# A change to a kernel

A Trainium2 kernel in Tile. Each change is traced through the code before it is run; then its result is given, and at the end why.

## The inputs

From the reference program:

~~~python
D_MODEL = 1024
BATCH = 1
SEQ = 1024
DEPTH = 2
CTX_LEN = 256
GRID_W = 64
BLOCK = 128
WINDOW = 128
ROPE_BASE = 10000.0
NORM_EPS = 1e-6
NEG_INF = -1e30
F32 = jnp.float32
MIX_W = D_MODEL
RW_HEAD = 64
RW_W = MIX_W // 4
RW_HEADS = RW_W // RW_HEAD
RW_DECAY_LORA = 32
RW_ICLR_LORA = 32
RW_GATE_LORA = 64
RW_GN_EPS = 64e-5
DF_W = MIX_W // 4
DF_HEADS = 4
DF_V = DF_W // DF_HEADS
DF_QK = DF_V // 2
GQ_W = MIX_W - RW_W - DF_W
GQ_HEAD = 64
GQ_HEADS = GQ_W // GQ_HEAD
GQ_KV = 2
GQ_GROUP = GQ_HEADS // GQ_KV
D_FF = ((8 * D_MODEL // 3 + 127) // 128) * 128
IN_SIZES = (RW_W, RW_W, RW_W, RW_GATE_LORA, 2 * RW_DECAY_LORA, 2 * RW_ICLR_LORA,
            DF_HEADS * 2 * DF_QK, DF_HEADS * 2 * DF_QK, DF_W,
            GQ_HEADS * GQ_HEAD, GQ_KV * GQ_HEAD, GQ_KV * GQ_HEAD)
IN_W = sum(IN_SIZES)
kernel_name = 'hybrid_rwkv7_diffattn_swa_prefix_dit'
_first_inputs = setup_inputs
_narrow_inputs = setup_inputs
~~~

The reference program's inputs, by name, type and shape:

~~~text
x: float32 [1, 1024, 1024]
c: float32 [1, 1024]
ctx: float32 [1, 256, 1024]
c_ctx: float32 [1024]
ada_w: float32 [2, 1024, 6144]
ada_b: float32 [2, 6144]
norm_g: float32 [2, 4, 1024]
w_in: float32 [2, 1024, 2496]
w_out: float32 [2, 1024, 1024]
rw_conv: float32 [2, 3, 768]
rw_w0: float32 [2, 2, 256]
rw_w_up: float32 [2, 2, 32, 256]
rw_a0: float32 [2, 2, 256]
rw_a_up: float32 [2, 2, 32, 256]
rw_g_up: float32 [2, 64, 256]
rw_k_k: float32 [2, 256]
rw_k_a: float32 [2, 256]
rw_r_k: float32 [2, 4, 64]
rw_ln_g: float32 [2, 256]
rw_ln_b: float32 [2, 256]
df_lambda: float32 [2, 4, 32]
df_norm_g: float32 [2, 64]
gq_sink: float32 [2, 8]
ff_w_gate: float32 [2, 1024, 2816]
ff_w_up: float32 [2, 1024, 2816]
ff_w_down: float32 [2, 2816, 1024]
ff_conv_w: float32 [2, 3, 2816]
ff_conv_b: float32 [2, 2816]
~~~

## The kernel

This version passes the check below. Parts that the changes do not touch are left out, as marked.

~~~python
import itertools
import math
from contextlib import ExitStack
import numpy as np
import concourse.bass as bass
import concourse.tile as tile
from concourse import mybir
from concourse._compat import with_exitstack
F32 = mybir.dt.float32
F32R = mybir.dt.float32r
BF16 = mybir.dt.bfloat16
I32 = mybir.dt.int32
AF = mybir.ActivationFunctionType
ALU = mybir.AluOpType
AX = mybir.AxisListType
PSUM = bass.MemoryType.PSUM
# ... lines 17 to 29 left out
DEPTH = 2
IB = 1
QR = 'sync'
QA = 'sync'
QN = 'sync'
QI = 'gpsimd'
SA = (6, 4)
SB = (7, 7)
LAG = 2
VT = ((), (1,3))
YB = 2
QB = 1
PKB = 12
SHARE = 1.0
# ... lines 44 to 50 stand in the diff
ABF = 8
NLO = "vp"
QF = "sync"
OPX = (1, 3, 5, 7)
# ... lines 55 to 61 stand in the diff
OPB = 1, 3, 3
ED = "p"
EX = "v"
EY = "v"
EZ = "p"
ES = "p"
EM = "v"
E1 = "p"
E2 = "v"
E3 = "p"
E4 = "v"
HB = 2
MRB = "od"
UFB = "ds"
ODB = 1
XB = 2
RRB = 2
PCP = ()
GRAM = 2
ADB = 0
# ... lines 82 to 91 stand in the diff
RB = 3
UB = 2
DF_HEADS = 4
DF_SCALE = 32 ** -0.5
LN2 = math.log(2.0)
GQ_SCALE = 64 ** -0.5
def host_consts():
    f = np.float32
    out = {}
    out["k_ident"] = np.eye(128, dtype=f)
    s = np.arange(64)
    strict = (s[:, None] < s[None, :]).astype(f)
# ... lines 104 to 114 left out
    same = (t[:, None] // 64) == (t[None, :] // 64)
# ... lines 116 to 124 left out
    sg = np.ones((128, 1), f)
# ... lines 126 to 130 left out
    out["k_band"] = band.reshape(128, 384)
# ... lines 132 to 135 left out
    tok = np.arange(1024)
    pos = np.stack([tok // 64, tok % 64], -1).astype(f)
    for nm, dim in (("df", 32), ("gq", 64)):
# ... lines 139 to 144 left out
        out[f"k_rope_{nm}"] = np.ascontiguousarray(
# ... lines 146 to 148 left out
class K:
    def __init__(self, ctx, tc, a, out, stop=None):
# ... lines 151 to 153 left out
        self.cp = ec(tc.tile_pool(name="const", bufs=1))
# ... lines 155 to 159 left out
    def nm(self, p):
        self.uid += 1
        return f"{p}{self.uid}"
    def sbuf(self, name, tags=(), side="left"):
        es = ExitStack()
        p = es.enter_context(self.tc.tile_pool(name=name, bufs=1, reuse_waits="tile", side=side))
        for t in tags:
            self.pools[t] = p
            es.callback(self.pools.pop, t)
        if not tags:
            self.mp = p
        return es
    def psum(self, name, banks, side="left"):
        es = ExitStack()
        self.pp = p = es.enter_context(self.tc.tile_pool(name=name, bufs=1, space=PSUM, reuse_waits="tile", side=side))
        for n, (t, k) in banks.items():
            self.banks[n] = (p, t, k)
            es.callback(self.banks.pop, n, None)
        return es
    def al(self, tag, shape, bufs=1, dt=F32, n=None):
        return self.pools.get(tag, self.mp).tile(shape, dt, tag=tag, bufs=bufs, name=self.nm(n or tag))
    def sm(self, shape, tag, bufs=2, dt=F32):
        return self.sp.tile(shape, dt, tag=tag, bufs=bufs, name=self.nm(tag))
    def bk(self, n):
        pool, tag, bufs = self.banks[n if n in self.banks else None]
        return pool.tile([128, 512], F32, tag=tag, bufs=bufs, name=self.nm(n))
    def dram(self, shape, n):
        return self.dp.tile(shape, F32, name=n, tag=n)
    def load(self, out, in_, q=None):
        (q or self.nc.sync).dma_start(out=out, in_=in_)
    def rsqrt(self, y, ss, scale, eps, n, op1=ALU.add, tag="n"):
# ... lines 191 to 195 left out
        v.tensor_scalar(out=t, in0=ss, scalar1=scale, scalar2=eps, op0=ALU.mult, op1=op1)
# ... lines 197 to 199 left out
        for _ in range(3):
# ... lines 201 to 209 left out
    def split(self, hi, lo, src, eh, el):
        nc = self.nc
        if eh == "a":
            nc.scalar.activation(hi, src, AF.Copy)
        elif eh == "v":
            nc.vector.tensor_copy(hi, src)
        else:
            nc.gpsimd.tensor_copy(hi, src)
        e = nc.vector if el == "v" else nc.gpsimd
        e.tensor_tensor(out=lo, in0=src, in1=hi, op=ALU.subtract)
    def mm3(self, out, lh, ll, rh, rl, first, last):
        mm = self.nc.tensor.matmul
        mm(out, lh, rh, start=first, stop=False)
        mm(out, lh, rl, start=False, stop=False)
        mm(out, ll, rh, start=False, stop=last)
    def consts(self):
        nc, a = self.nc, self.a
        self.ident = self.cp.tile([128, 128], F32, name="ident", tag="ident")
# ... lines 228 to 233 left out
        self.scr_gk = self.dram([2, 192, T], "scr_gk")
# ... lines 235 to 244 left out
        nc.scalar.activation(t, r, AF.Tanh, scale=0.5)
# ... lines 246 to 248 left out
        nc.tensor.transpose(ps[:, :16], t, self.ident[:16, :16])
        self.sT = self.cp.tile([128, 8, 2], F32, name="sT", tag="sT")
        nc.vector.tensor_copy(self.sT.rearrange("p k s -> p s k"), ps[:, :16].rearrange("p (s k) -> p s k", s=2))
    def ada(self, l, chunks, bufs):
        nc, a = self.nc, self.a
        for j in chunks:
            ps = self.bk("ada")
            c = slice(j * 256, j * 256 + 256)
# ... lines 257 to 271 left out
            for q in range(4):
                r = slice(32 * q, 32 * q + 2)
# ... lines 274 to 279 left out
    def ada_first(self):
        nc, a = self.nc, self.a
        rows = self.al("xj", [128, 128], 1, n="brow")[:24]
# ... lines 283 to 285 left out
        nc.tensor.transpose(pt[:, :24], rows, self.ident[:24, :24])
# ... lines 287 to 289 left out
        for j in range(4):
# ... lines 291 to 297 left out
            nc.scalar.activation(m, ps[0:2], AF.Copy)
            for k in range(4):
                c = 4 * j + k
                nc.tensor.transpose(pt[:, 2 * c:2 * c + 2], m[:, 128 * k:128 * k + 128], self.ident[:2, :2])
        m = self.sm([128, 40], "modm", 2)
        mv = m[:, 0:32].rearrange("p (s i k) -> p s i k", s=2, i=2)
        nc.vector.tensor_tensor(out=m[:, 0:32].rearrange("p (s j) -> p s j", s=2), in0=pt[:, :32].rearrange("p (j s) -> p s j", s=2),
                                in1=b[:, 0:16].unsqueeze(1).broadcast_to([128, 2, 16]), op=ALU.add)
        A = self.sm([128, 2, 8], "modA", 2)
        nc.vector.scalar_tensor_tensor(out=A, in0=mv[:, :, 1], scalar=1.0, in1=b[:, 16:24].unsqueeze(1).broadcast_to([128, 2, 8]),
                                       op0=ALU.add, op1=ALU.mult)
        return A, mv[:, :, 0]
    def modT(self, l, part):
# ... lines 311 to 317 left out
        nc.tensor.transpose(ps[:, :40], r, self.ident[:40, :40])
        m = self.sm([128, 40], "modm", 2)
        nc.vector.tensor_copy(m, ps[:, :40])
        A = self.sm([128, 2, 8], "modA", 2)
        mv = m[:, 0:32].rearrange("p (s i k) -> p s i k", s=2, i=2)
        nc.vector.scalar_tensor_tensor(
            out=A, in0=mv[:, :, 1], scalar=1.0, in1=m[:, 32:40].unsqueeze(1).broadcast_to([128, 2, 8]),
            op0=ALU.add, op1=ALU.mult)
        return A, mv[:, :, 0]
    def params(self, l):
# ... lines 328 to 337 left out
        nc.tensor.transpose(ps[:, :116], r, self.ident[:116, :116])
# ... lines 339 to 364 left out
        for t in self.Rb:
            nc.gpsimd.memset(t, 0.0)
        self.lnp = c("lnp", [128, 2, 256])
        self.load(self.lnp[:, 0], a["rw_ln_g"][l].partition_broadcast(128))
        self.load(self.lnp[:, 1], a["rw_ln_b"][l].partition_broadcast(128))
        self.gup = c("gup", [64, 256])
        self.load(self.gup, a["rw_g_up"][l])
    def at_params(self, l):
        nc, a = self.nc, self.a
        self.dng = self.sm([128, 64], "dng", 1)
        self.load(self.dng, a["df_norm_g"][l].partition_broadcast(128))
# ... lines 376 to 382 stand in the diff
        nc.vector.tensor_tensor(out=lp, in0=lv[:, 0:4:2], in1=lv[:, 1:4:2], op=ALU.mult)
        ls = self.sm([128, 4], "ls", 1)
        nc.vector.tensor_reduce(out=ls[:, 0:2], in_=lp, axis=AX.X, op=ALU.add)
        nc.scalar.activation(ls[:, 0:2], ls[:, 0:2], AF.Exp)
        li = 0.8 - 0.6 * math.exp(-0.3 * l)
        nc.vector.tensor_tensor(out=ls[:, 2:3], in0=ls[:, 1:2], in1=ls[:, 0:1], op=ALU.subtract)
        nc.vector.tensor_scalar(out=ls[:, 3:4], in0=ls[:, 2:3], scalar1=-li, scalar2=None, op0=ALU.add)
        self.nlam = ls[:, 3:4]
        nc.vector.tensor_scalar(out=self.dng, in0=self.dng, scalar1=1.0 - li, scalar2=None, op0=ALU.mult)
    def mask(self, tag, r):
        m = self.al(tag, [128, 4])
# ... lines 394 to 402 stand in the diff
            if t < NCTX:
                return self.a["ctx"][0, t * 128:(t + 1) * 128, :]
            return self.a["x"][0, (t - NCTX) * 128:(t - NCTX + 1) * 128, :]
        return self.scr_x[i][t * 128:(t + 1) * 128, :]
    def norm_hT(self, *args, **kw):
        K.together(self.norm_steps(*args, **kw))
    def norm_rows(self, src, tiles):
        nc = self.nc
        n = len(tiles)
        ss = self.sm([128, 4], "nss", 2)
        rs = self.sm([128, 4], "nrs", 2)
        xs = []
        for i, t in enumerate(tiles):
            x = self.al("x", [128, D], self.xb)
            self.load(x, self.xsrc(src, t))
            if self.rs is None:
                j = self.al("xj", [128, D], 1, BF16)
                nc.scalar.activation(j, x, AF.Square, accum_out=ss[:, i:i + 1])
            xs.append(x)
# ... lines 422 to 428 left out
    def norm_steps(self, src, tiles, A, SH, dst, one=None, hb=HB):
# ... lines 430 to 434 left out
        for k in range(KD):
            ps = self.bk("hTp")
            for i in range(n):
                nc.tensor.transpose(ps[:, i * 128:(i + 1) * 128], xs[i][:, k * 128:(k + 1) * 128], self.ident)
            p = ps[:, :w] if one is None else ps[:, one:one + 1]
            h = self.al("h", [128, 384], hb)[:, :w if one is None else 1]
            nc.scalar.activation(h, p, AF.Identity, scale=A[:, s, k:k + 1], bias=SH[:, s, k:k + 1])
            hi, lo = dst(k)
            self.split(hi, lo, h, "v", NLO[k % 2])
            yield
    GROUPS = (((2, 3, 4), (0, 1)), ((5, 6, 7), (8, 9)))
    def load_hT(self, *args):
        h = []
        K.together(self.load_steps(h, *args))
        return h
    def load_steps(self, h, src, g, half, A, SH):
        tiles = self.GROUPS[g][half]
        n = 128 * len(tiles)
        w = n
        h += [self.al("hB" if half else f"hA{g}", [128, 2, w], 8, F32R) for _ in range(KD)]
        yield from self.norm_steps(src, tiles, A, SH, lambda k: (h[k][:, 0], h[k][:, 1]))
    def wchunk(self, l, cols):
# ... lines 457 to 459 left out
        K.together(self.wsteps(out, l, cols, w2))
        return out
    def wsteps(self, out, l, cols, slots):
        for k in range(KD):
# ... lines 464 to 468 left out
            self.split(hi[:, :w], lo[:, :w], r[:, :w], "a", "v" if k % 2 else "p")
            out.append((hi, lo))
            yield
    def fm_proj(self, W, o, m, evac, g, halves):
        for i in halves:
# ... lines 474 to 478 left out
            evac(ps[:m, :n], slice(t0, t0 + n))
    def rw_proj(self, W, o, j, g, halves):
        def evac(ps, tok):
            st = self.al("stg", [128, 384], 4)[:, :tok.stop - tok.start]
            self.nc.scalar.activation(st, ps, AF.Copy)
            self.load(self.scr_raw[j][:, tok], st)
        self.fm_proj(W, o, 128, evac, g, halves)
    def rw_lora(self, W, o_gd, o_wd, g, halves):
        nc = self.nc
        def egd(ps, tok):
            st = self.al("stg", [128, 384], 4)[:64, :tok.stop - tok.start]
            nc.scalar.activation(st, ps, AF.Tanh, scale=0.5)
            nc.gpsimd.tensor_scalar(out=st, in0=st, scalar1=1.0, scalar2=0.5, op0=ALU.add, op1=ALU.mult)
            self.load(self.scr_sg[:, tok], st)
        def ewa(ps, tok):
            st = self.al("stg", [128, 384], 4)[:, :tok.stop - tok.start]
            nc.scalar.activation(st[0:64], ps[0:64], AF.Tanh)
            nc.vector.tensor_copy(st[64:128], ps[64:128])
            self.load(self.scr_wa[:, tok], st)
        self.fm_proj(W, o_wd, 128, ewa, g, (1, 0))
        self.fm_proj(W, o_gd, 64, egd, g, halves)
    def tm_proj(self, W, i, j, w):
        ps = self.bk("tm")
        c = slice(j * 128, j * 128 + 128)
# ... lines 503 to 505 left out
    def rope(self, dst, ps, tab, g, dim):
# ... lines 507 to 511 left out
        nc.vector.tensor_tensor(out=t1[:, :w].rearrange("p (g d) -> p g d", g=g), in0=pv,
                                in1=tab[:, 0:dim].unsqueeze(1).broadcast_to([128, g, dim]), op=ALU.mult)
# ... lines 514 to 517 left out
        for h in range(2):
            nc.vector.tensor_tensor(out=o5[:, :, :, h], in0=p5[:, :, :, 1 - h],
                                    in1=s4[:, :, h].unsqueeze(1).broadcast_to([128, g, 2, hf]), op=ALU.mult)
        nc.gpsimd.tensor_tensor(out=dst, in0=t1[:, :w], in1=t2[:, :w], op=ALU.add)
    def parts(self, x, src, n, w, d, scale=1.0):
# ... lines 523 to 525 left out
        if scale != 1.0:
            nc.vector.tensor_scalar(out=sv, in0=sv, scalar1=scale, scalar2=None, op0=ALU.mult)
        nc.scalar.activation(xv[:, :, 0], sv, AF.Copy)
# ... lines 529 to 532 left out
        for i0 in range(0, n, 4):
# ... lines 534 to 544 left out
    def attn_proj(self, l, g, W0=None, done=None):
# ... lines 546 to 548 left out
        for base, cols in self.ATTN:
            W = W0 if W0 and base == 0 else self.wchunk(l, cols)
            for i, j, t in [(i, j, t) for i in range(2) for j, t in enumerate(self.GROUPS[g][i])]:
# ... lines 552 to 554 left out
                tok = slice(t * 128, t * 128 + 128)
# ... lines 556 to 600 left out
    def in_rwkv(self, l, g):
        last = l == DEPTH - 1
        hv = (0,) if last and g == 0 else (1, 0)
        W = self.wchunk(l, [(512, 448)])
# ... lines 605 to 607 left out
        W = self.wchunk(l, [(0, 512)])
# ... lines 609 to 627 left out
    def in_first(self, l, src, done):
        A, SH = self.mod
# ... lines 630 to 638 left out
        for _ in self.attn_proj(l, 0, self.W0, done):
# ... lines 640 to 672 left out
        two = lambda: [[[None] * 5 for _ in range(2)] for _ in range(2)]
# ... lines 674 to 677 left out
    def rw_prep(self, st, ct, pr, last, x=""):
        nc = self.nc
        v, wc = st["v"][ct], st["wc"]
        vv, gp, act, mm = nc.vector, nc.gpsimd, nc.scalar, nc.tensor.matmul
# ... lines 682 to 688 left out
        sl = slice(c0, c0 + 256)
# ... lines 690 to 695 left out
        act.activation(sq, k, AF.Square, scale=kkw)
# ... lines 697 to 705 left out
        vv.tensor_tensor(out=th, in0=pw.rearrange("p (i d c) -> p i d c", i=2, d=2),
                         in1=w0c.unsqueeze(1).broadcast_to([128, 2, 2, 128]), op=ALU.add)
        act.activation(th, th, AF.Tanh, scale=0.5)
        yield
        thh = tmp([128, 2, 2, 128], "thh", F32R)
        act.activation(thh, th, AF.Copy, bias=1.0)
        thl = tmp([128, 2, 2, 128], "thl", F32R)
        vv.scalar_tensor_tensor(out=thl, in0=th, scalar=1.0, in1=thh, op0=ALU.add, op1=ALU.subtract)
# ... lines 714 to 719 left out
        vv.scalar_tensor_tensor(out=kk, in0=k, scalar=kkw, in1=ps[:, :256], op0=ALU.mult, op1=ALU.mult)
# ... lines 721 to 723 left out
        for d in range(2):
            mm(pa[:, d * 256:d * 256 + 256], self.lora[64:128, d * 256 + ct * 128:d * 256 + ct * 128 + 128], wa[64:128],
               start=True, stop=True)
            act.activation(ta[:, d], pa[:, d * 256:d * 256 + 256], AF.Tanh, scale=0.5,
                           bias=ph[:, 2 * d + ct:2 * d + ct + 1])
        kb2 = k.unsqueeze(1).broadcast_to([128, 2, 256])
        kd = tmp([128, 2, 256], "kd")
        act.activation(kd, ta, AF.Identity, scale=ph[:, 4 + ct:5 + ct], bias=ph[:, 6 + ct:7 + ct])
        vv.tensor_tensor(out=kd, in0=kd, in1=kb2, op=ALU.mult)
        vv.scalar_tensor_tensor(out=ta, in0=ta, scalar=1.0, in1=kk.unsqueeze(1).broadcast_to([128, 2, 256]),
                                op0=ALU.add, op1=ALU.mult)
# ... lines 735 to 768 left out
        gp.tensor_tensor(out=bs, in0=kd[:, 0], in1=kd[:, 1], op=ALU.add)
        vv.scalar_tensor_tensor(out=bs, in0=bs, scalar=rkw, in1=r, op0=ALU.mult, op1=ALU.mult)
# ... lines 771 to 778 left out
    def rw_system(self, st, ct, b, p0):
        nc = self.nc
        dst = self.scr_n[b].rearrange("(s d c h z i j) -> c d z i h s j", d=2, c=2, h=2, z=2, i=32, j=32)
        for h in range(2):
            ps = self.bk("sys")
            hp = slice(64 * h, 64 * h + 64)
# ... lines 785 to 798 left out
        vv = nc.vector if INV[self.l][b] == "v" else nc.gpsimd
# ... lines 800 to 820 left out
    def rw_gram(self, st, s):
        nc = self.nc
        mm, vv = nc.tensor.matmul, nc.vector
# ... lines 824 to 827 left out
        for d in range(2):
            c = self.chunk(d, s)
            for ct in range(2):
                x = (2 * d + ct) * 128
                for h in range(2):
                    hp = slice(64 * h, 64 * h + 64)
# ... lines 834 to 875 left out
    def rw_step(self, st, s, last):
        nc = self.nc
        mm, vv, act = nc.tensor.matmul, nc.vector, nc.scalar
# ... lines 879 to 883 left out
        if R is not None:
            if s < 19:
                Rw = self.al("Rw", [128, 4, 64], 1)
                for h in range(2):
                    hp = slice(64 * h, 64 * h + 64)
# ... lines 889 to 911 left out
        if s < 19:
            pr = self.bk("y")
            for ct, d, x in CD:
                for h in range(2):
                    hc = slice(d * 128 + 64 * h, d * 128 + 64 * h + 64)
                    mm(pr[64 * h:64 * h + 64, x + 64 * h:x + 64 * h + 64], kv[:, ct, hc], kv[:, ct, 256 + hc.start:256 + hc.stop], start=True, stop=True)
            Rn = st["R"] = self.Rb[s % len(self.Rb)]
            for h in range(2):
                hp = slice(64 * h, 64 * h + 64)
# ... lines 921 to 943 left out
    def rw_readout(self, st, tiles, tag="rt", bufs=6, end=False):
        nc = self.nc
        vv, gp, act, mm = nc.vector, nc.vector if end else nc.gpsimd, nc.scalar, nc.tensor.matmul
        tmp = lambda sh, n, dt=F32: self.al(tag, sh, bufs, dt, n)
        sl = slice(tiles[0], tiles[1] + 1, tiles[1] - tiles[0])
# ... lines 949 to 954 left out
        gp.tensor_tensor(out=xm, in0=xm, in1=x1, op=ALU.add)
        x8 = xm.rearrange("p t (a v) -> p (t a) v", v=64)
        bc = lambda ap, n: ap.unsqueeze(2).broadcast_to([128, n, 64])
        vv.tensor_reduce(out=m, in_=x8, axis=AX.X, op=ALU.add)
        vv.tensor_scalar(out=m, in0=m, scalar1=1.0 / 64, scalar2=None, op0=ALU.mult)
        gp.tensor_tensor(out=x8, in0=x8, in1=bc(m, 8), op=ALU.subtract)
# ... lines 961 to 963 left out
        vv.tensor_reduce(out=vs, in_=sq, axis=AX.X, op=ALU.add)
        self.rsqrt(rs, vs, 1.0 / 64, GEPS, 8, tag="g")
        yield
        gp.tensor_tensor(out=x8, in0=x8, in1=bc(rs, 8), op=ALU.mult)
# ... lines 968 to 978 left out
        gp.tensor_tensor(out=x8, in0=x8, in1=bv.rearrange("p t a v -> p (t a) v"), op=ALU.add)
# ... lines 980 to 983 left out
        vv.tensor_tensor(out=xm, in0=pg.rearrange("p (t c) -> p t c", t=2), in1=xm, op=ALU.mult)
# ... lines 985 to 994 left out
    def together(*gs):
        gs = list(gs)
# ... lines 997 to 1002 left out
    def beside(*gs):
        gs = list(gs)
# ... lines 1005 to 1059 left out
    def cast(self, out, in_):
        self.nc.gpsimd.dma_start(out=out, in_=in_)
    def ones(self, k, r):
        self.nc.gpsimd.memset(k[r:r + 8].bitcast(F32), 1.0)
    def max_rows(self, q, r, nm, n, mask, bank="mT"):
        nc = self.nc
        ms = self.al("ms", [128, 8], 3, F32R)
        if n < 4:
            nc.gpsimd.memset(ms.bitcast(F32), 0.0)
        nc.vector.tensor_copy(ms[:, 0:n], nm)
        nc.vector.tensor_tensor(out=ms[:, 4:4 + n], in0=nm, in1=ms[:, 0:n], op=ALU.subtract)
        ps = self.bk(bank)
        nc.tensor.matmul(ps[r:r + 8, 0:128], ms.bitcast(F32), self.ident, start=True, stop=True)
        nc.vector.tensor_tensor(out=q[r:r + 8].rearrange("p (b t) -> p b t", b=n),
                                in0=ps[r:r + 8, 0:128].unsqueeze(1).broadcast_to([8, n, 128]),
                                in1=mask[r:r + 8, 0:n].unsqueeze(2).broadcast_to([8, n, 128]), op=ALU.mult)
    def unflip(self, o, n, d, tag, bank="yT"):
        nc = self.nc
        s = self.al(tag, [65, 512], 1, n="oT")[:d]
        nc.scalar.activation(s[:, :n * 128], o[0:d, :n * 128], AF.Copy)
        ps = self.bk(bank)
        for i in range(n):
            nc.tensor.transpose(ps[:, i * d:i * d + d], s[:, i * 128:i * 128 + 128], self.ident[0:d, 0:d])
        return ps[:, :n * d].rearrange("p (t d) -> p t d", t=n)
# ... lines 1084 to 1106 left out
    def blend(*gs):
        gs = [[0.0, i, t, g] for i, (g, t) in enumerate(gs)]
# ... lines 1109 to 1127 left out
    def neg_log(self, y, L, n):
# ... lines 1129 to 1133 left out
        for _ in range(3):
            self.nc.scalar.activation(e, y, AF.Exp)
            v.tensor_tensor(out=e, in0=e, in1=L, op=ALU.mult)
            v.scalar_tensor_tensor(out=y, in0=y, scalar=1.0, in1=e, op0=ALU.add, op1=ALU.subtract)
    def df_units(self, l, late):
        nc = self.nc
        vv, act, gp, mm = nc.vector, nc.scalar, nc.gpsimd, nc.tensor.matmul
        last = l == DEPTH - 1
        units = {}
        groups = [(2, 4), (6, 4)] if last else [(0, 2), (2, 4), (6, 4)]
        for hd in range(DF_HEADS):
            hs = {}
            def head(hd=hd, hs=hs):
                self.flush(late, 0)
                k = self.al("ks", [128, 2, T], 1, F32R)
                self.cast(k[0:96], self.scr_df[1, hd].rearrange("m r t -> r m t"))
                self.ones(k, 96)
                hs["K"] = [k[:, m] for m in range(2)]
                hs["v"] = self.al("vh", [128, NT, 64], VHB)
                self.load(hs["v"], self.scr_v[hd].rearrange("(t p) d -> p t d", p=128))
            def finish(o, t0, nt, hd=hd):
# ... lines 1155 to 1157 left out
                gp.tensor_tensor(out=sq, in0=y, in1=y, op=ALU.mult)
                ss, rs = self.al("dss", [128, 4], 2)[:, :nt], self.al("drs", [128, 4], 2)[:, :nt]
                vv.tensor_reduce(out=ss, in_=sq, axis=AX.X, op=ALU.add)
                self.rsqrt(rs, ss, 1.0 / 64, NEPS, nt, tag="d")
                gp.tensor_tensor(out=sq, in0=y, in1=rs.unsqueeze(2).broadcast_to([128, nt, 64]), op=ALU.mult)
                gp.tensor_tensor(out=sq, in0=sq, in1=self.dng.unsqueeze(1).broadcast_to([128, nt, 64]), op=ALU.mult)
                self.load(self.scr_y[t0 * 128:(t0 + nt) * 128, 256 + hd * 64:320 + hd * 64].rearrange("(t p) d -> p t d", p=128), sq)
            for gi, (t0, nt) in enumerate(groups):
                nk = 2 if t0 < NCTX else NT
                us = {}
                def scores(t0=t0, nt=nt, nk=nk, us=us, hs=hs, first=gi == 0, head=head, hd=hd):
# ... lines 1169 to 1171 left out
                    tok = slice(t0 * 128, (t0 + nt) * 128)
                    q = self.al("qs", [128, 2, 512], QSB, F32R)
                    self.cast(q[0:96, :, :nt * 128], self.scr_df[0, hd, :, :, tok].rearrange("m r t -> r m t"))
                    us["q"] = [q[:, m, :nt * 128] for m in range(2)]
                    nc_ = 3 if nk > 2 else 1
                    nm, L = (self.al(n, [128, nc_, 2, nt], 3) for n in ("dnm", "dL"))
                    K2 = hs["K"]
                    def chunk(c, m, i, s):
                        act.activation(s, s, AF.Exp, bias=nm[:, c, m, i:i + 1],
                                       accum_out=L[:, c, m, i:i + 1])
                    for b in range(0, nt, 2):
                        for m in range(2):
                            s = self.bk("ds")
                            for i in range(2):
                                mm(s[:, i * 256:i * 256 + 256], us["q"][m][0:96, (b + i) * 128:(b + i) * 128 + 128], K2[m][0:96, 0:256],
                                   start=True, stop=True)
                            vv.tensor_reduce(out=nm[:, 0, m, b:b + 2], in_=s.rearrange("p (i k) -> p i k", i=2), axis=AX.X,
                                             op=ALU.max, negate=True)
# ... lines 1190 to 1194 left out
                        for i in range(b, b + 2):
                            for m in range(2):
                                for c in range(2):
                                    s = self.bk("ds")
                                    mm(s, us["q"][m][0:96, i * 128:i * 128 + 128], K2[m][0:96, 256 + 512 * c:768 + 512 * c],
                                       start=True, stop=True)
                                    vv.tensor_reduce(out=nm[:, 1 + c, m, i:i + 1], in_=s, axis=AX.X, op=ALU.max, negate=True)
# ... lines 1202 to 1204 left out
                    rows, tot = f(nm[:, 0]), f(L[:, 0])
                    if nc_ > 1:
                        rows, tot = (f(self.al(n, [128, 2, nt], 3)) for n in ("dmn", "dtot"))
                        f4 = lambda t: t.rearrange("p c m b -> p c (m b)")
                        vv.tensor_tensor(out=rows, in0=f(nm[:, 0]), in1=f(nm[:, 1]), op=ALU.min)
                        vv.tensor_tensor(out=rows, in0=rows, in1=f(nm[:, 2]), op=ALU.min)
                        vv.tensor_tensor(out=f4(nm), in0=rows.unsqueeze(1).broadcast_to([128, 3, 2 * nt]), in1=f4(nm), op=ALU.subtract)
                        act.activation(nm, nm, AF.Exp)
                        vv.tensor_tensor(out=L, in0=L, in1=nm, op=ALU.mult)
                        vv.tensor_tensor(out=tot, in0=f(L[:, 0]), in1=f(L[:, 1]), op=ALU.add)
                        vv.tensor_tensor(out=tot, in0=tot, in1=f(L[:, 2]), op=ALU.add)
# ... lines 1216 to 1218 left out
                    for m in range(2):
                        self.max_rows(us["q"][m], 96, rows[:, m * nt:m * nt + nt], nt, self.mask8d, MRB)
                    yield 0.5
                def values(t0=t0, nt=nt, nk=nk, us=us, hs=hs, finish=finish):
                    w = nt * 128
                    v = hs["v"]
                    o = self.bk("od")
                    pair = []
                    def result():
                        s = self.al("doT", [128, 512], 1)[:, :w]
                        act.activation(s, o[:, :w], AF.Copy)
                        u = self.bk(UFB)
                        for i in range(nt):
                            mm(u[:, i * 64:i * 64 + 64], s[:, i * 128:i * 128 + 128], self.fold, start=True, stop=True)
                        finish(u[:, :nt * 64].rearrange("p (t d) -> p t d", t=nt), t0, nt)
                    for j in range(nk):
                        p = self.al("p", [128, 2, 512], PTB)
                        for m in range(2):
                            s = self.bk("ds")
                            mm(s[:, :w], hs["K"][m][0:104, j * 128:j * 128 + 128], us["q"][m][0:104, :w], start=True, stop=True)
                            act.activation(p[:, m, :w], s[:, :w], AF.Exp)
                        if j in PCP:
                            gp.tensor_scalar(out=p[:, 1, :w], in0=p[:, 1, :w], scalar1=self.nlam, scalar2=None, op0=ALU.mult)
                            gp.tensor_tensor(out=p[:, 0, :w], in0=p[:, 0, :w], in1=p[:, 1, :w], op=ALU.add)
                        else:
                            vv.scalar_tensor_tensor(out=p[:, 0, :w], in0=p[:, 1, :w], scalar=self.nlam, in1=p[:, 0, :w], op0=ALU.mult, op1=ALU.add)
                        pair.append((j, p))
                        def product(pair=tuple(pair)):
                            for j, p in pair:
                                r = 64 * (j % 2)
                                mm(o[r:r + 64, :w], v[:, j], p[:, 0, :w], start=j < 2, stop=j >= nk - 2)
                            if j == nk - 1:
                                result()
                        if j % 2:
                            late.append(product)
                            pair.clear()
                        self.flush(late, DLD[l])
                        yield 1.7 if nt == 4 else 0.9
                units[hd, gi] = (scores, values, *((13.0, 17.0) if nk > 2 else (2.5, 2.0)))
        n = len(groups)
        return [units[h, g] + (0 if g else h * n,) for h in range(DF_HEADS) for g in range(n)]
    def gq_units(self, l, late):
        nc = self.nc
        vv, act, gp, mm = nc.vector, nc.scalar, nc.gpsimd, nc.tensor.matmul
# ... lines 1263 to 1268 stand in the diff
                hs["K"] = []
# ... lines 1270 to 1369 stand in the diff
        for h in range(2):
            j = self.al(junk, [128, 512], UB if junk == "fu" else 1, BF16)
            nc.scalar.activation(j, y[h], AF.Square, accum_out=ss[:, h:h + 1])
        nc.vector.tensor_tensor(out=ss[:, 2:3], in0=ss[:, 0:1], in1=ss[:, 1:2], op=ALU.add)
        self.rsqrt(rs, ss[:, 2:3], 1.0 / D, NEPS, 1, tag="o")
        for h in range(2):
            c = slice(h * 512, h * 512 + 512)
            t = self.al("cv", [128, 512], 2, n="po")
            nc.vector.scalar_tensor_tensor(out=t, in0=y[h], scalar=rs, in1=gate[:, c], op0=ALU.mult, op1=ALU.mult)
            nc.gpsimd.tensor_tensor(out=x[:, c], in0=x[:, c], in1=t, op=ALU.add)
        self.load(out, x)
    def op_weights(self, l):
        if l == DEPTH - 1:
            slots = ["wo"] * 8 + ["fwh"] * 3 + ["wo"] + ["wl"] * 3 + ["wraw"]
        else:
            slots = ["fwh"] * 3 + ["fraw"] + ["dh"] * 2 + ["dl"] * 2 + ["yacc"] * 5 + ["wl"] * 2 + ["wraw"]
        bufs = dict(fwh=3, fraw=2, wraw=3, dh=2, dl=2, yacc=5, wl=3, wo=9)
        self.W = [[], []]
        for i, t in enumerate(slots):
            h, k = divmod(i, KD)
            rt, rb = dict(wl=("wraw", 3), wraw=("xj", 1)).get(t, ("wr", 2))
            r = self.al(rt, [128, 512], rb, n="wr")
            self.load(r, self.a["w_out"][l, k * 128:(k + 1) * 128, h * 512:h * 512 + 512])
            if t == "fraw":
# ... lines 1394 to 1397 left out
            self.split(hi, lo, r, "a", "v" if k % 2 else "p")
            self.W[h].append((hi, lo))
            yield
    def outproj(self, l, src, dst, A2):
        nc = self.nc
        last = l == DEPTH - 1
        W, done = self.W, 0
        blk, todo = self.ffn_first(dst, *A2)
        rest = todo[-1][1]
        self.rs, sums = self.sm([128, NT], "rows", 2), self.sm([128, 2, NT], "rsum", 1)
# ... lines 1408 to 1410 left out
        def head(t):
            y = self.al("fraw", [128, D], 2, n="y") if last else self.al("y", [128, D], OPB[1])
# ... lines 1413 to 1416 left out
            for b in range(2):
                ps = self.bk("yTo")
                for i in range(4):
                    k = 4 * b + i
                    nc.tensor.transpose(ps[:, i * 128:i * 128 + 128], y[:, k * 128:k * 128 + 128], self.ident)
                p3 = ps.rearrange("p (k t) -> p k t", k=4)
                nc.scalar.activation(yh[:, 4 * b:4 * b + 4], p3, AF.Copy)
                nc.vector.tensor_tensor(out=yl[:, 4 * b:4 * b + 4], in0=p3, in1=yh[:, 4 * b:4 * b + 4], op=ALU.subtract)
            return x, yh, yl
        tiles = list(range(NCTX if last else 0, NT))
        nxt = head(tiles[0])
        for t in tiles:
# ... lines 1429 to 1439 left out
            def end(t=t, o=o, gate=gate, x=x, junk="xj" if t == NT - 1 else "fu"):
                self.post(o, self.sm([128, 4], "oss", 3), self.sm([128, 1], "ors", 3), gate, x,
                          self.scr_x[dst][t * 128:t * 128 + 128, :], junk)
                for h in range(2):
                    nc.scalar.activation(self.al(junk, [128, 512], UB if junk == "fu" else 1, BF16), x[:, h * 512:h * 512 + 512], AF.Square, accum_out=sums[:, h, t:t + 1])
            ready = [p for p in todo if p[1] <= done]
# ... lines 1446 to 1449 left out
            if last or t < NT - 1:
                end()
                done = t + 1
# ... lines 1453 to 1457 left out
        def finish():
            end()
            rows(rest, NT)
        return blk, finish
    FFN = (
# ... lines 1463 to 1469 left out
    def ffn_blocks(self, g):
        n = self.FFN[self.l][g][0]
        return {b: [self.al(t, [128, 2, n], 8, F32R, "h" + b) for _ in range(4)]
                for b, t in (("11", "hA0"), ("21", "hA0"), ("22", "fB"), ("T3", "fB"))}
    def ffn_first(self, src, A, SH):
        n, subs, zeros, halo, nb = self.FFN[self.l][0]
        blk = self.ffn_blocks(0)
        for half, z in zeros:
            for b in ("22", "T3") if half else ("11", "21"):
# ... lines 1479 to 1484 left out
    def ffn_rows(self, src, tiles, r=128, slots=None):
        xs = []
        for t in tiles:
            x = (self.al("x", [128, D], self.xb) if slots is None else self.al(slots, [128, D], 3, n="x"))[:r]
            self.load(x, self.xsrc(src, t)[:r])
            self.nc.vector.tensor_scalar(out=x, in0=x, scalar1=self.rs[:r, t:t + 1], scalar2=None, op0=ALU.mult)
            xs.append(x)
        return xs
    def ffn_part(self, src, tiles, segs, A, SH, blk):
# ... lines 1494 to 1497 left out
        for kk in range(4):
            low = {}
# ... lines 1500 to 1520 left out
    def ffn_second(self, src, A, SH):
        nc = self.nc
        vv, gp = nc.vector, nc.gpsimd
        n, subs, zeros, halo, _ = self.FFN[self.l][1]
# ... lines 1525 to 1533 left out
        for x, (ts, segs) in zip(xs, subs):
            for kk in range(4):
                for b, k in enumerate((kk, kk + 4)):
# ... lines 1537 to 1539 left out
                    for half, c0, t0, w in segs:
                        nc.scalar.activation(raws[kk][:, half, b, c0:c0 + w], ps[:, t0:t0 + w], AF.Identity,
                                             scale=A[:, 0, k:k + 1], bias=SH[:, 0, k:k + 1])
# ... lines 1543 to 1561 left out
    def ffn_T(self, blk):
        vv, gp = self.nc.vector, self.nc.gpsimd
# ... lines 1564 to 1586 left out
    def gate_up(self, f, order, blk, res):
        nc, a, l = self.nc, self.a, self.l
        vv, act, gp = nc.vector, nc.scalar, nc.gpsimd
        ft = lambda sh, tag, bufs, dt=F32: self.al(tag, sh, bufs, dt)
        n = self.FFN[l][0][0]
        W = 2 * n
# ... lines 1593 to 1621 left out
        P = {}
        def add(o, x, y, op=ALU.add):
            vv.tensor_tensor(out=o, in0=x, in1=y, op=op)
        for p in order:
# ... lines 1626 to 1630 left out
            if order is self.LAST:
                if p == "P6":
                    act.activation(u, ps, AF.Copy)
                elif p == "P5":
                    q = ft([128, W], *(("cv", 4) if l == DEPTH - 1 else ("fraw", 2)))
                    q2 = q.rearrange("p (a c) -> p a c", a=2)
# ... lines 1637 to 1675 left out
    def ffn_last(self, l, src, A, SH, blk, todo, rows):
        nc, a = self.nc, self.a
        vv, act, gp = nc.vector, nc.scalar, nc.gpsimd
        ft = lambda sh, tag, bufs, dt=F32: self.al(tag, sh, bufs, dt)
        n = self.FFN[l][0][0]
        W = 2 * n
# ... lines 1682 to 1718 left out
        sums, rs = self.sm([128, 3, 8], "fss", 1), self.sm([128, 8], "frs", 1)
# ... lines 1720 to 1731 left out
        for t0 in (0, 4):
# ... lines 1733 to 1737 left out
            def products(i, f, g, d):
                for h in range(2):
                    hs = slice(512 * h, 512 * h + 512)
# ... lines 1741 to 1761 left out
    def ffn(self, l, src, A, SH, dst, nxt, before):
        nc, a = self.nc, self.a
        vv, act, gp, mm = nc.vector, nc.scalar, nc.gpsimd, nc.tensor.matmul
        last = l == DEPTH - 1
        nm = self.nm
# ... lines 1767 to 1770 left out
        W = 2 * n
# ... lines 1772 to 1776 left out
        for g in range(2):
# ... lines 1778 to 1807 left out
            def down(f0, fin=iter(()), side=iter(())):
                for i, (t, c) in enumerate(tiles):
                    for h in range(2):
# ... lines 1811 to 1813 left out
                        hs = slice(h * 512, h * 512 + 512)
# ... lines 1815 to 1898 left out
            done = finish
    def run(self):
        for l in range(DEPTH):
# ... lines 1902 to 1936 left out
            units = self.df_units(l, late)
# ... lines 1938 to 2003 left out
def kernel(**inputs):
# ... lines 2005 to 2009 left out
    hc = host_consts()
    arrays, args = {}, []
    for name in ARGS + CONSTS:
        arr = np.ascontiguousarray(np.asarray(inputs[name] if name in ARGS else hc[name]))
        arrays[f"in_{name}_dram"] = arr
        args.append(nc.dram_tensor(f"in_{name}_dram", arr.shape, _mybir.dt.from_np(arr.dtype), kind="ExternalInput").ap())
    args.append(nc.dram_tensor("out_0_dram", (1, 1024, 1024), F32, kind="ExternalOutput").ap())
# ... lines 2017 to 2020 left out
~~~

## The check

Each version is built for the chip and then run in the instruction-level simulator with its race detector on. The run must end, and the outputs must be finite and agree with the reference within bounds. A version can fail by a data race, a semaphore race, a deadlock, NaN or inf, wrong values, a read of memory that it has not written, or a refusal by the build. The simulator fills memory that was never written with NaN and refuses most reads of bytes that still belong to an earlier tile. Tile gives a tile its slot at its first write; tiles of one tag take their slots in the order in which the code first writes them, while other ready work may be reordered; a deadlock over slots is found when the kernel is built.

## Change 1, to the kernel above

~~~diff
--- before.py
+++ after.py
@@ -44,7 +44,7 @@
 AHD = (0.3, 0.3)
 AHG = (0.05, 0.05)
 LEAD = (2, 2)
-GQL = (2, 2)
+GQL = (1, 1)
 ADS = (4, 4)
 HPG = (0, 0)
 HPA = (0, 0)
@@ -55,7 +55,7 @@
 VHB = 1
 QSB = 3
 PTB = 3
-GPB = 4
+GPB = 3
 TL = True
 BASE = ("hA0", "fB", "x", "xj", "h")
 DLD = (1, 1)
@@ -82,10 +82,7 @@
 HPO = (4000, 1000)
 INV = ('pvp', 'vpp')
 RSP = ""
-GXB = 2
-GDL = (4, 4)
-GHI = "v"
-GLO = "p"
+GDL = (1, 1)
 RT = "x", "x", "dr", "dh", "dl"
 NX = 2
 FA = 2
@@ -376,7 +373,7 @@
         self.sink = self.sm([128, 8], "sink", 1)
         self.load(self.sink, a["gq_sink"][l].partition_broadcast(128))
         self.nsink = self.sm([128, 8], "nsink", 1)
-        nc.vector.tensor_scalar(out=self.nsink, in0=self.sink, scalar1=-1.0 / GQ_SCALE, scalar2=None, op0=ALU.mult)
+        nc.vector.tensor_scalar(out=self.nsink, in0=self.sink, scalar1=-1.0, scalar2=None, op0=ALU.mult)
         lv = self.al("lv", [128, 4, 32])
         self.load(lv.rearrange("p a b -> p (a b)"), a["df_lambda"][l].rearrange("a b -> (a b)").partition_broadcast(128))
         lp = self.al("lp", [128, 2, 32])
@@ -394,9 +391,9 @@
         self.load(m[r:r + 8], self.a["k_mask8"])
         return m
     def gq_consts(self):
-        self.mask8 = self.mask("mask8", 64)
-        self.identr = self.al("identr", [128, 128], 1, F32R)
-        self.nc.vector.tensor_copy(self.identr, self.ident)
+        self.gfold = self.al("gfold", [128, 64])
+        for i in range(2):
+            self.nc.gpsimd.tensor_copy(self.gfold[64 * i:64 * i + 64], self.ident[64 * i:64 * i + 64, 64 * i:64 * i + 64])
         self.band3 = None
     def xsrc(self, i, t):
         if i < 0:
@@ -1263,6 +1260,7 @@
         t1 = 2 if l == DEPTH - 1 else 0
         units = []
         H = [{}, {}]
+        prev = [None]
         for qt, g in ((qt, g) for qt in range(t1, NT) for g in range(2)):
             hs = H[g]
             def head(g=g, hs=hs):
@@ -1270,100 +1268,123 @@
                 for i in range(2):
                     kk = self.al("hA0", [128, 768], 8, F32R, "kg"), self.al("fB", [128, 512], 8, F32R, "kg")
                     hs["K"].append(kk)
-                    r = 128 - 64 * i
                     for k, tok in zip(kk, (slice(0, 768), slice(768, T))):
-                        self.cast(k[0:r], self.scr_gk[g, 128 * i:128 * i + r, tok])
-                        if i:
-                            self.ones(k, 64)
+                        if i == 0:
+                            self.cast(k, self.scr_gk[g, 0:128, tok])
+                        else:
+                            self.cast(k[0:64], self.scr_gk[g, 128:192, tok])
+                            self.cast(k[64:128], self.scr_gk[g, 128:192, tok])
                 raw = self.al("hA0", [128, NT, 64], 8, n="gvr")
                 self.load(raw, self.scr_v[4 + g].rearrange("(t p) d -> p t d", p=128))
-                v = [self.al(t, [128, n, 129], b, F32R, "gv") for t, n, b in (("hA0", 5, 8), ("fB", 4, 8), ("gv", 1, 2))]
+                v = [self.al(t, [128, n, 128], b, F32R, "gv") for t, n, b in (("hA0", 5, 8), ("fB", 4, 8), ("gv", 1, 2))]
                 for x, r in zip(v, (raw[:, 0:5], raw[:, 5:9], raw[:, 9:10])):
-                    gp.memset(x[:, :, 64:65].bitcast(F32), 1.0)
-                    self.split(x[:, :, 0:64], x[:, :, 65:129], r, "v", "p")
+                    self.split(x[:, :, 0:64], x[:, :, 64:128], r, "v", "p")
                 hs["v"] = [x[:, i] for x in v for i in range(x.shape[1])]
-            us = {}
+            us = {"before": prev[0]}
+            prev[0] = us
             kts = [0, 1] + (list(range(max(qt - 1, 2), min(qt + 1, NT - 1) + 1)) if qt >= NCTX else [])
             def scores(g=g, qt=qt, kts=kts, us=us, hs=hs, head=head):
                 if qt == t1:
                     head()
                 KH, KL = hs["K"]
-                q = self.al(*(("x" if qt % 2 else "fraw", [128, 2, 512], 2) if l == DEPTH - 1 else ("x", [128, 2, 512], 3)), F32R, "gq")
-                q1, q2 = us["q1"], us["q2"] = q[:, 0], q[:, 1]
+                q = self.al("x", [128, 2, 512], self.xb, F32R, "gq")
+                q1, q2 = q[:, 0], q[:, 1]
                 if qt >= NCTX and self.band3 is None:
-                    self.band3 = self.al("band3", [128, 384], 1, F32R)
-                    self.cast(self.band3, self.a["k_band"])
+                    self.band3 = self.al("band3", [128, 384]) if l == DEPTH - 1 else self.al("cv", [128, 384], 2, n="band3")
+                    self.load(self.band3, self.a["k_band"])
                 src = self.scr_gq[qt, :, 4 * g:4 * g + 4]
                 self.cast(q1.rearrange("p (h t) -> p h t", h=4), src)
-                self.cast(q2[0:64].rearrange("p (h t) -> p h t", h=4), src[0:64])
+                for i in range(2):
+                    self.cast(q2[64 * i:64 * i + 64, 256 * i:256 * i + 256].rearrange("p (h t) -> p h t", h=2), src[0:64, 2 * i:2 * i + 2])
                 nloc = len(kts) - 2
                 m2 = self.al("gmx", [128, 2, 4], 2)
-                def prod(o, h, k0, n):
-                    hc = slice(h * 128, h * 128 + 128)
+                nm = us["nm"] = self.al("gnm", [128, 4], 3)
+                L = us["L"] = self.al("gL", [128, 2, 4], 3)
+                us["P"] = [None] * 4
+                hc = lambda h: slice(h * 128, h * 128 + 128)
+                def pieces(k0, n):
                     for i0, i1 in ((k0, min(k0 + n, 6)), (max(k0, 6), k0 + n)):
                         if i0 < i1:
-                            c, x = slice((i0 % 6) * 128, (i0 % 6 + i1 - i0) * 128), slice((i0 - k0) * 128, (i1 - k0) * 128)
-                            mm(o[:, x], q1[:, hc], KH[i0 // 6][:, c], start=True, stop=False)
-                            mm(o[:, x], q2[0:64, hc], KL[i0 // 6][0:64, c], start=False, stop=True)
-                for h in range(0, 4, 2):
-                    s = self.bk("gs")
-                    for i in range(2):
-                        prod(s[:, i * 256:i * 256 + 256], h + i, 0, 2)
-                    vv.tensor_reduce(out=m2[:, 0, h:h + 2], in_=s.rearrange("p (i k) -> p i k", i=2), axis=AX.X, op=ALU.max, negate=True)
-                    yield 0.5
-                if nloc:
-                    for h in range(4):
-                        s = self.bk("gs")
-                        prod(s[:, :nloc * 128], h, kts[2], nloc)
+                            yield i0 // 6, slice((i0 % 6) * 128, (i0 % 6 + i1 - i0) * 128), slice((i0 - k0) * 128, (i1 - k0) * 128)
+                def main(o, h, k, c):
+                    mm(o, q1[:, hc(h)], KH[k][:, c], start=True, stop=False)
+                def rest(o, h, k, c):
+                    r = slice(64 * (h // 2), 64 * (h // 2) + 64)
+                    mm(o, q2[r, hc(h)], KL[k][r, c], start=False, stop=True)
+                for hp in ((0, 2), (1, 3)):
+                    if hp[0] and us["before"]:
+                        while not us["before"].get("done"):
+                            yield 0.3
+                    n2 = slice(hp[0], 4, 2)
+                    sl = []
+                    if nloc:
+                        sl = [self.bk("gs") for _ in hp]
+                        for k, c, x in pieces(kts[2], nloc):
+                            for f in (main, rest):
+                                for s, h in zip(sl, hp):
+                                    f(s[:, x], h, k, c)
                         b = (kts[2] - qt + 1) * 128
-                        vv.tensor_tensor_reduce(out=s[:, :nloc * 128], in0=s[:, :nloc * 128], in1=self.band3[:, b:b + nloc * 128], scale=-1.0, scalar=3.0e38,
-                                                op0=ALU.add, op1=ALU.min, accum_out=m2[:, 1, h:h + 1])
-                        yield 0.5
-                nm = us["nm"] = self.al("gnm", [128, 4], 3)
-                vv.tensor_tensor(out=nm, in0=m2[:, 0], in1=self.nsink[:, 4 * g:4 * g + 4], op=ALU.min)
-                if nloc:
-                    vv.tensor_tensor(out=nm, in0=nm, in1=m2[:, 1], op=ALU.min)
-                self.max_rows(q2, 64, nm, 4, self.mask8)
-                yield 0.3
+                        for s, h in zip(sl, hp):
+                            vv.tensor_tensor_reduce(out=s[:, :nloc * 128], in0=s[:, :nloc * 128], in1=self.band3[:, b:b + nloc * 128],
+                                                    scale=-GQ_SCALE, scalar=3.0e38, op0=ALU.add, op1=ALU.min, accum_out=m2[:, 1, h:h + 1])
+                    sc = self.bk("gs")
+                    for i, h in enumerate(hp):
+                        x = slice(256 * i, 256 * i + 256)
+                        main(sc[:, x], h, 0, slice(0, 256))
+                        rest(sc[:, x], h, 0, slice(0, 256))
+                    vv.tensor_reduce(out=m2[:, 0, n2], in_=sc.rearrange("p (i k) -> p i k", i=2), axis=AX.X, op=ALU.max, negate=True)
+                    vv.scalar_tensor_tensor(out=nm[:, n2], in0=m2[:, 0, n2], scalar=GQ_SCALE, in1=self.nsink[:, 4 * g + hp[0]:4 * g + 4:2],
+                                            op0=ALU.mult, op1=ALU.min)
+                    if nloc:
+                        vv.tensor_tensor(out=nm[:, n2], in0=nm[:, n2], in1=m2[:, 1, n2], op=ALU.min)
+                    yield 1.2
+                    for i, h in enumerate(hp):
+                        P = us["P"][h] = self.al("fraw", [128, 640], 2, n="ge") if h == 3 else self.al("ge", [128, 640], 5)
+                        if nloc:
+                            act.activation(P[:, 256:256 + nloc * 128], sl[i][:, :nloc * 128], AF.Exp, bias=nm[:, h:h + 1], scale=-1.0,
+                                           accum_out=L[:, 1, h:h + 1])
+                        act.activation(P[:, 0:256], sc[:, 256 * i:256 * i + 256], AF.Exp, bias=nm[:, h:h + 1], scale=GQ_SCALE,
+                                       accum_out=L[:, 0, h:h + 1])
+                    yield 1.2
             def values(g=g, qt=qt, kts=kts, us=us, hs=hs):
-                KH, KL = hs["K"]
-                q1, q2 = us["q1"], us["q2"]
                 o = self.bk("o")
+                n = len(kts)
                 def result():
                     es = self.al("ges", [128, 4], 2)
-                    vv.scalar_tensor_tensor(out=es, in0=us["nm"], scalar=GQ_SCALE, in1=self.sink[:, 4 * g:4 * g + 4], op0=ALU.mult, op1=ALU.add)
+                    gp.tensor_tensor(out=es, in0=us["nm"], in1=self.sink[:, 4 * g:4 * g + 4], op=ALU.add)
                     act.activation(es, es, AF.Exp)
-                    u = self.unflip(o, 4, 65, "xj")
-                    vv.tensor_tensor(out=es, in0=u[:, :, 64], in1=es, op=ALU.add)
+                    for i in range(2 if n > 2 else 1):
+                        gp.tensor_tensor(out=es, in0=us["L"][:, i], in1=es, op=ALU.add)
                     vv.reciprocal(out=es, in_=es)
+                    s = self.al("xj", [128, 512], 1, n="oT")
+                    act.activation(s, o, AF.Copy)
+                    u = self.bk("yT")
+                    for h in range(4):
+                        mm(u[:, h * 64:h * 64 + 64], s[:, h * 128:h * 128 + 128], self.gfold, start=True, stop=True)
                     y = self.al("gy", [128, 4, 64], 1)
-                    vv.tensor_tensor(out=y, in0=u[:, :, 0:64], in1=es.unsqueeze(2).broadcast_to([128, 4, 64]), op=ALU.mult)
+                    vv.tensor_tensor(out=y, in0=u[:, :256].rearrange("p (h d) -> p h d", h=4), in1=es.unsqueeze(2).broadcast_to([128, 4, 64]), op=ALU.mult)
                     self.load(self.scr_y[qt * 128:qt * 128 + 128, 512 + g * 256:768 + g * 256], y.rearrange("p h d -> p (h d)"))
                 for i, kt in enumerate(kts):
-                    s = self.bk("gs")
-                    c = slice(kt % 6 * 128, kt % 6 * 128 + 128)
-                    mask = kt >= 2 and kt != qt
-                    if mask:
-                        b = (qt - kt + 1) * 128
-                        mm(s.rearrange("p (h t) -> p h t", h=4), self.identr,
-                           self.band3[:, b:b + 128].unsqueeze(1).broadcast_to([128, 4, 128]), start=True, stop=False)
-                    mm(s, KH[kt // 6][:, c], q1, start=not mask, stop=False)
-                    mm(s, KL[kt // 6][0:72, c], q2[0:72], start=False, stop=True)
-                    x = self.al("gx", [128, 512], GXB)
+                    t = self.bk("gs")
+                    for h in range(4):
+                        nc.tensor.transpose(t[:, h * 128:h * 128 + 128], us["P"][h][:, i * 128:i * 128 + 128], self.ident)
                     p = self.al("gp", [128, 2, 512], GPB, F32R)
-                    act.activation(x, s, AF.Exp, scale=GQ_SCALE)
-                    self.split(p[:, 1], p[:, 0], x, GHI, GLO)
+                    act.activation(p[:, 1], t, AF.Copy)
+                    vv.tensor_tensor(out=p[:, 0], in0=t, in1=p[:, 1], op=ALU.subtract)
+                    if i == n - 1:
+                        us["done"] = True
                     def product(i=i, kt=kt, p=p):
                         v = hs["v"][kt]
-                        mm(o[0:65], v[:, 0:65], p[:, 1], start=i == 0, stop=False)
-                        mm(o[0:64], v[:, 65:129], p[:, 1], start=False, stop=False)
-                        mm(o[0:65], v[:, 0:65], p[:, 0], start=False, stop=i == len(kts) - 1)
-                        if i == len(kts) - 1:
+                        high = lambda: mm(o, v, p[:, 1], start=i == 0, stop=i == n - 1)
+                        low = lambda: mm(o[0:64], v[:, 0:64], p[:, 0], start=False, stop=False)
+                        for f in (low, high) if i else (high, low):
+                            f()
+                        if i == n - 1:
                             result()
                     late.append(product)
                     self.flush(late, GDL[l])
                     yield 1.4
-            units.append((scores, values, 3.3, 6.5, 0))
+            units.append((scores, values, 5.0 if len(kts) > 2 else 3.0, 1.4 * len(kts), 0))
         return units
     def post(self, y, ss, rs, gate, x, out, junk):
         nc = self.nc
~~~

### Trace

1. The diff, hunk by hunk.
- Constants: `GQL` (1,1), `GPB` 3 slots for tag "gp", `GDL` (1,1); `GXB`, `GHI`, `GLO` removed.
- `nsink` becomes `-sink`, unscaled.
- `gq_consts`: `mask8` and `identr` go; `gfold` [128,64] F32 is written by two GpSimd copies from `ident`.
- `head`: KL is loaded twice, onto partitions 0:64 and 64:128; v becomes [128,n,128], hi in 0:64, lo in 64:128, no ones column.
- `scores`: q always in tag "x"; `band3` F32, tag "band3" or "cv"; q2 is split by head pair over partition halves; up to three "gs" banks at once; Exp writes P [128,640] into "ge" (5) or "fraw" (2); sums in "gL".
- `values`: transposes of P into "gs", split into "gp", products into o[0:128], fold into "yT".

2. Who writes the q2 bytes that are read? i=0 writes `q2[0:64, 0:256]` (heads 0, 1), i=1 writes `q2[64:128, 256:512]` (heads 2, 3). `rest` reads `q2[r, hc(h)]` with r=64·(h//2): h=0 reads [0:64, 0:128], h=1 [0:64, 128:256], h=2 [64:128, 256:384], h=3 [64:128, 384:512]. All lie in written quarters. `KL[k][r, c]` is written on both halves, and both operands start at the same partition.

3. `pieces`. qt=2: kts=[0,1,2,3], nloc=2, piece (2,4), c=256:512, b=(2−2+1)·128=128. qt=5: kts[2]=4, nloc=3, pieces (4,6) with x=0:256 and (6,7) with k=1, c=0:128, x=256:384; b=0. qt=9: tiles 8, 9, k=1, c=256:512, b=0, width 256. The 768 and 512 columns hold these.

4. Is the band read the right way round? The old `scores` read `band3[:, b:b + nloc * 128]` at the same b with queries on partitions. The old `values` used the mirrored offset for keys on partitions; that use is gone. The mask now enters P directly through s, on the diagonal tile too; the contents of `k_band` stand in left-out lines.

5. Arithmetic. s becomes −scale·(score+band), with m2[:,1] its minimum. m2[:,0] is −max of the raw context score, times `GQ_SCALE` in `scalar_tensor_tensor`. So nm = −max(scaled scores, sink). Local Exp: scale −1, bias nm, gives exp(scale·(score+band) − max). Context Exp: scale `GQ_SCALE`, bias nm. `es` = exp(sink+nm) + L[:,0] + L[:,1]. With n=2, `range(1)` skips the unwritten L[:,1], and `if nloc` guards m2[:,1]. A −1e30 band gives s≈1.25e29, finite, and Exp yields 0. The formula matches a softmax with sink.

6. Accumulation flags in the score banks. Per piece each bank gets `main` (start) then `rest` (stop) on the same columns. The second piece's start clears the bank's bits after the first piece has finished; the Trainium skill, "PSUM — Partial Sum Buffer", says this clears bits and leaves data. In sc the order is main, rest, main, rest, so h=0 is complete before h=2's start.

7. Row tiles in one bank? The same page says different row tiles of one tiling mode cannot write one bank at once. In the local part, rest(h0) on rows 0:64 goes to sl[0] and rest(h2) on rows 64:128 to sl[1]: different banks. In sc, rest(h0) on rows 0:64 and rest(h2) on rows 64:128 share a bank, but main(h2), a K=128 matmul over all rows, is issued between them. The two K=64 matmuls are not neighbours on TensorE, and they write columns 0:256 and 256:512. This is the closest approach to the rule; the full-array matmul between them is what separates them.

8. Two engines on one bank. sc: VectorE reduces, then ScalarE reads with bias nm, which depends on that reduce. sl: VectorE rewrites in place, ScalarE follows through data. t: ScalarE copies, and the VectorE subtract reads `p[:, 1]` from that copy, with one PSUM input only. The GpSimd ops in `result` touch es, nm, sink and L, all SBUF.

9. P coverage. Columns 0:256 and 256:256+128·nloc are written; `values` reads i·128 for i<n=2+nloc, at most 640. The transpose is F32 to F32 with `ident`, as in `outproj`. A "fraw" slot holds [128,1024] F32 in the last layer and [128,644] in layer 0, both larger than P.

10. Products into o. i=0: high with start writes all 128 partitions, then low adds to 0:64. i=n−1: low comes first, and high closes with stop; n≥2, so first and last differ. Rows 0:64 hold vhi·phi + vhi·plo, rows 64:128 hold vlo·phi. Both start at partition 0 with F32R operands. `gfold` stacks two 64×64 identities, so `mm(u, s[:, h block], gfold)` adds the halves and returns queries on partitions, where `es` lives. Each fold has start and stop on its own columns.

11. "gs" slots. A pair holds sl[0], sl[1], sc until its Exps: three slots together, since nm needs all three. The passing code held one per step. The bank count is left out. With only three banks, transposes of the earlier unit written after these would wait for the Exps, which need P slots.

12. P slots. Unit u takes "ge" for h=0, 2, 1, in that order, and "fraw" for h=3. Unit 0: slots 0, 1, 2. Unit 1, pair (0,2): slots 3, 4, free without waiting. Its h=1 needs a sixth tile, so a slot of unit 0, released by unit 0's last transposes. The loop `while not us["before"].get("done")` holds pair (1,3), banks included, until those transposes and their copies are written in the code. Unit 2's pair (0,2) reuses slots of unit 0, which was done before unit 1's second pair. At most 3+2=5 are live; "fraw" holds 2.

13. Does the wait loop end? It needs `values` of the earlier unit to advance beside it. The driver and its use of `GQL` are left out; a lead of 1 fits one `scores` ahead of one `values`.

14. Other tags. "gp": 3 slots; with `GDL` 1 the queue keeps about one product, so two are live plus one. nm and L (3 slots) live until `result`, flushed during the next unit's `values`: units u, u+1, u+2 at most. `band3` in "cv" is live through layer 0's attention; the printed users of "cv" are `post` and `gate_up`, later. q is released at the end of `scores`, earlier than before.

15. Removed names. `mask8`, `identr`, "gx" and q2's max rows have no printed reader left; df uses `mask8d`. The waits they carried were data edges of removed instructions. Space: "ge" adds 12,800 B per partition, `gfold` 256 B; "gx" frees 4,096, "gp" 4,096, `identr` 512. Net growth is about 4.3 KiB; the total cannot be formed.

16. Weighing. No printed line shows a certain fault. Possible ones, in order met: SBUF space or a slot deadlock over "gs" at build, both resting on unseen counts, then a bank conflict in sc. The riskiest new access is `rest(sc[:, x], h, 0, ...)` from two row halves, separated by `main(sc[:, x], ...)`; the P reuse is closed by the "done" loop. The forecast is a pass, with moderate confidence.

Verdict before the run: it passes the check (chance of passing: 62 in 100).

### Result

The version failed with a data race.

~~~text
PsumBankConflict: PSUM bank conflict (core 0): PE WRITE(gs2386_11319) and the earlier PE WRITE(gs2386_11319) both use PSUM bank 0, partitions 0-31, and nothing orders them: the earlier instruction is PE instruction #4819 and engine PE is only synchronized with PE instructions through #4815. PSUM collision: two Tensor Engine matmuls from different row tiles (stationary operands at SBUF partitions 0 and 64, tiling mode 64x128) write the same PSUM bank quadrant (partitions 0-127 and 0-127) without ordering. The PE array runs different row tiles of one tiling mode concurrently; on trn2 this is NRT error 1004 (PSUM_COLLISION) at 4 or more fp32 columns per matmul and silently wrong sums at 1-2 columns.
Prior Instruction I-11321 :  PE Matmult wait:S[DMASW1_49]>=80 out=[dt.float32@gs2386_11319_set:[[512, 128], [1, 256]]] in=[dt.float32r@kg2376_11295_set:[[768, 64], [1, 256]], dt.float32r@gq2382_11312_set+512:[[1024, 64], [1, 128]]] start_tensor_calc=False stop_tensor_calc=True tile_size=(64, 128) tile_position=(0, 0) 
Current Instruction I-11323 :  PE Matmult wait:S[DMASW2_49]>=80 out=[dt.float32@gs2386_11319_set+256:[[512, 128], [1, 256]]] in=[dt.float32r@kg2376_11295_set+49152:[[768, 64], [1, 256]], dt.float32r@gq2382_11312_set+66304:[[1024, 64], [1, 128]]] start_tensor_calc=False stop_tensor_calc=True tile_size=(64, 128) tile_position=(64, 0)  update:S[PE_49]++1
~~~

## Trying a fix

The message names two 64-row writes to bank 0, columns 0:256 and 256:512: I-11321 at tile position (0, 0) and I-11323 at (64, 0). They are `rest` for heads 0 and 2 in `sc`, because `64 * (h // 2)` gives 0 and 64. PE is synchronized only through #4815, the earlier write is #4819. Step 7 took `main` for head 2, issued between them, as separation; a full-array matmul is queue order, not a wait. Disjoint columns do not help either. Heads 1 and 3 repeat the slip; the local products write separate banks. Both context heads need one row tile within `sc`. `KL` already holds the same rows in both halves, so only q2 rows 0:64 of heads 2 and 3 are missing. The local row pairing stays.

~~~diff
--- before.py
+++ after.py
@@ -1295,6 +1295,6 @@
                 src = self.scr_gq[qt, :, 4 * g:4 * g + 4]
                 self.cast(q1.rearrange("p (h t) -> p h t", h=4), src)
-                for i in range(2):
-                    self.cast(q2[64 * i:64 * i + 64, 256 * i:256 * i + 256].rearrange("p (h t) -> p h t", h=2), src[0:64, 2 * i:2 * i + 2])
+                self.cast(q2[0:64].rearrange("p (h t) -> p h t", h=4), src[0:64])
+                self.cast(q2[64:128, 256:512].rearrange("p (h t) -> p h t", h=2), src[0:64, 2:4])
                 nloc = len(kts) - 2
                 m2 = self.al("gmx", [128, 2, 4], 2)
@@ -1309,6 +1309,6 @@
                 def main(o, h, k, c):
                     mm(o, q1[:, hc(h)], KH[k][:, c], start=True, stop=False)
-                def rest(o, h, k, c):
-                    r = slice(64 * (h // 2), 64 * (h // 2) + 64)
+                def rest(o, h, k, c, low=False):
+                    r = slice(0, 64) if low or h < 2 else slice(64, 128)
                     mm(o, q2[r, hc(h)], KL[k][r, c], start=False, stop=True)
                 for hp in ((0, 2), (1, 3)):
@@ -1332,5 +1332,5 @@
                         x = slice(256 * i, 256 * i + 256)
                         main(sc[:, x], h, 0, slice(0, 256))
-                        rest(sc[:, x], h, 0, slice(0, 256))
+                        rest(sc[:, x], h, 0, slice(0, 256), True)
                     vv.tensor_reduce(out=m2[:, 0, n2], in_=sc.rearrange("p (i k) -> p i k", i=2), axis=AX.X, op=ALU.max, negate=True)
                     vv.scalar_tensor_tensor(out=nm[:, n2], in0=m2[:, 0, n2], scalar=GQ_SCALE, in1=self.nsink[:, 4 * g + hp[0]:4 * g + 4:2],
~~~

Every `rest` into `sc` now uses rows 0:64, so no bank receives two row tiles of one tiling mode without a semaphore between them; a reused bank waits for its readers. The products are unchanged, since both halves of `KL` and of q2 for heads 2 and 3 carry equal values. No tile, slot or byte is added. The remaining risk is a later fault in `values` or the numerical bounds, which the first failure may have hidden; a pass is likelier than not. Chance of passing: 78 in 100.

The patched version passed the check.

The message reports the fault for heads 0 and 2, and the run bears the cause out; that heads 1 and 3 share it follows from the code, since the patch changes both pairs at once. The patched version was not run on a chip. The patch cures the fault and gives up only the row split of the two context `rest` products; the local split stays. "No tile, slot or byte is added" holds for allocated space only: the `q2` casts also load heads 2 and 3 into rows 0:64, 64·256 more elements per unit. No other printed place needs mending.

## Why change 1 failed

The rule is in the message and in the Trainium skill, "PSUM — Partial Sum Buffer": different row tiles of one tiling mode writing one bank and quadrant need software synchronisation, whatever the columns. Before the change, `prod` also packed two heads into one bank, but both read `q2[0:64, hc]`, so a single row tile wrote it.

An overlap at 256 columns would raise error 1004 on a chip. Whether the full-array matmul in between prevents that overlap was not tested there.

The trace in hindsight. Step 7 found the exact pair and the rule, then closed it wrongly: "the full-array matmul between them is what separates them." It assumed that an intervening matmul makes the first `rest` complete before the second starts. The page it cited leaves synchronisation between row tiles to software. Matmuls starting and ending in program order does not mean that one ends before a later one starts. Its second comfort, "they write columns 0:256 and 256:512", is void, because the guard is by bank × quadrant, not by address.

Step 16 named this access the riskiest new one, but repeated the closure and forecast a pass; its statement that no printed line shows a certain fault falls with step 7. Its other worries, SBUF space and "gs" slots, were not faults: the patched version keeps those allocations and passes. The indices in steps 2 and 3 recount correctly, and so do the sizes that step 15 lists; its net growth leaves out that in layer 0 the 1,536 bytes of `band3` move to tag "cv".

To carry over. When a change moves the operands of a matmul that uses only some of the array's row groups, such as K=64, to another start partition, list every matmul of that tiling mode writing the same PSUM bank and quadrant. Check that they share a row tile or have between them a semaphore wait that covers the earlier one, or an explicit drain; otherwise give each row tile its own bank. To the race detector, disjoint columns or another matmul issued in between is no ordering.
